# Expert pipeline of the MoE stage: order of the second-to-last unit's down projection and combine, the overflow block, and the last paired unit

A Trainium2 kernel in Tile, reviewed for correctness before it was run.

## The reference

~~~python
import math
import jax
import jax.numpy as jnp
from jax import lax
import numpy as np
D_MODEL = 1024
BATCH = 1
SEQ = 256
DEPTH = 1
N_HEADS_A = 8
HEAD_DIM_A = 64
WIDTH_A = N_HEADS_A * HEAD_DIM_A
KV_RANK = 256
N_HEADS_IDX = 8
HEAD_DIM_IDX = 64
TOPK_MAX = 256
Q_BLOCK = 128
N_BUCKETS = 32
MAX_DISTANCE = 128
N_HEADS_M = 4
HEAD_DIM_M = 128
WIDTH_M = N_HEADS_M * HEAD_DIM_M
CONV_WIDTH = 4
CHUNK = 64
N_GROUPS = 4
EXPERTS_PER_GROUP = 4
N_EXPERTS = N_GROUPS * EXPERTS_PER_GROUP
TOP_K_EXP = 2
D_EXPERT = 512
LN_EPS = 1e-5
ALPHA = (2.0 * DEPTH) ** 0.25
BETA = (8.0 * DEPTH) ** -0.25
IN_SPLITS = (
    WIDTH_A,
    KV_RANK,
    N_HEADS_IDX * HEAD_DIM_IDX,
    HEAD_DIM_IDX,
    N_HEADS_IDX,
    2 * WIDTH_M,
    WIDTH_M,
    N_HEADS_M,
    N_HEADS_M,
    WIDTH_M,
    D_MODEL,
    D_MODEL,
)
D_IN = sum(IN_SPLITS)
kernel_name = "hybrid_dsa_mlstm_hmoe_deepnorm"
def split_cols(h):
    idx = np.cumsum(IN_SPLITS)[:-1].tolist()
    return jnp.split(h, idx, axis=-1)
def layer_norm(x, g, b):
    xf = x.astype(jnp.float32)
    mu = jnp.mean(xf, axis=-1, keepdims=True)
    var = jnp.mean(jnp.square(xf - mu), axis=-1, keepdims=True)
    return ((xf - mu) * lax.rsqrt(var + LN_EPS) * g + b).astype(x.dtype)
def rms_norm(x, g):
    xf = x.astype(jnp.float32)
    return (xf * lax.rsqrt(jnp.mean(xf * xf, axis=-1, keepdims=True) + LN_EPS) * g).astype(x.dtype)
def t5_bucket(dist):
    max_exact = N_BUCKETS // 2
    d = jnp.maximum(dist, 0)
    ratio = jnp.log(jnp.maximum(d, 1).astype(jnp.float32) / max_exact) / math.log(MAX_DISTANCE / max_exact)
    large = jnp.minimum(max_exact + (ratio * (N_BUCKETS - max_exact)).astype(jnp.int32), N_BUCKETS - 1)
    return jnp.where(d < max_exact, d, large)
def causal_conv(u, w, b):
    out = lax.conv_general_dilated(
        u, w[:, None, :], window_strides=(1,), padding=[(CONV_WIDTH - 1, 0)],
        dimension_numbers=("NWC", "WIO", "NWC"), feature_group_count=u.shape[-1])
    return out + b
def dsa_attention(q, c_kv, q_idx, k_idx, w_idx, w_uk, w_uv, rel_bias):
    B, S = q.shape[0], q.shape[1]
    topk = min(TOPK_MAX, S // 4)
    n_blk = S // Q_BLOCK
    key_pos = jnp.arange(S)
    q_lat = jnp.einsum("bshd,rhd->bshr", q, w_uk) * (HEAD_DIM_A ** -0.5)
    def block(i):
        t0 = i * Q_BLOCK
        qi = lax.dynamic_slice_in_dim(q_idx, t0, Q_BLOCK, axis=1)
        wi = lax.dynamic_slice_in_dim(w_idx, t0, Q_BLOCK, axis=1)
        ql = lax.dynamic_slice_in_dim(q_lat, t0, Q_BLOCK, axis=1)
        qpos = t0 + jnp.arange(Q_BLOCK)
        dots = jnp.einsum("bthd,bsd->bths", qi, k_idx)
        score = jnp.einsum("bth,bths->bts", wi, jax.nn.relu(dots)).astype(jnp.float32)
        causal = key_pos[None, :] <= qpos[:, None]
        score = jnp.where(causal[None], score, -jnp.inf)
        _, sel = lax.top_k(score, topk)
        valid = sel <= qpos[None, :, None]
        c_sel = jax.vmap(lambda c, ix: c[ix])(c_kv, sel)
        logits = jnp.einsum("bthr,btkr->bthk", ql, c_sel).astype(jnp.float32)
        bias = rel_bias[t5_bucket(qpos[None, :, None] - sel)].astype(jnp.float32)
        logits = logits + jnp.moveaxis(bias, -1, 2)
        logits = jnp.where(valid[:, :, None, :], logits, -jnp.inf)
        p = jax.nn.softmax(logits, axis=-1).astype(c_sel.dtype)
        return jnp.einsum("bthk,btkr->bthr", p, c_sel)
    o_lat = lax.map(block, jnp.arange(n_blk))
    o_lat = jnp.moveaxis(o_lat, 0, 1).reshape(B, S, N_HEADS_A, KV_RANK)
    return jnp.einsum("bshr,rhd->bshd", o_lat, w_uv)
def mlstm(q, k, v, i_pre, f_pre):
    B, S, NH, D = q.shape
    NC = S // CHUNK
    f32 = jnp.float32
    def to_chunks(a):
        a = a.astype(f32).reshape((B, NC, CHUNK) + a.shape[2:])
        return jnp.moveaxis(a, 3, 1)
    qc, kc, vc = to_chunks(q), to_chunks(k) * (D ** -0.5), to_chunks(v)
    ic, fc = to_chunks(i_pre), to_chunks(f_pre)
    log_f = jax.nn.log_sigmoid(fc)
    bcum = jnp.cumsum(log_f, axis=-1)
    b_last = bcum[..., -1]
    causal = jnp.tril(jnp.ones((CHUNK, CHUNK), dtype=bool))
    logD = jnp.where(causal, bcum[..., :, None] - bcum[..., None, :] + ic[..., None, :], -jnp.inf)
    log_w_end = b_last[..., None] - bcum + ic
    m_loc = jnp.max(log_w_end, axis=-1)
    w_end = jnp.exp(log_w_end - m_loc[..., None])
    C_loc = jnp.einsum("bncs,bncsk,bncsv->bnckv", w_end, kc, vc)
    n_loc = jnp.einsum("bncs,bncsk->bnck", w_end, kc)
    def step(carry, inp):
        C, n, m = carry
        Cl, nl, ml, bl = inp
        m_new = jnp.maximum(bl + m, ml)
        a = jnp.exp(bl + m - m_new)
        c = jnp.exp(ml - m_new)
        C_new = a[..., None, None] * C + c[..., None, None] * Cl
        n_new = a[..., None] * n + c[..., None] * nl
        return (C_new, n_new, m_new), (C, n, m)
    init = (jnp.zeros((B, NH, D, D), f32), jnp.zeros((B, NH, D), f32), jnp.zeros((B, NH), f32))
    xs = (jnp.moveaxis(C_loc, 2, 0), jnp.moveaxis(n_loc, 2, 0),
          jnp.moveaxis(m_loc, 2, 0), jnp.moveaxis(b_last, 2, 0))
    _, (C_prev, n_prev, m_prev) = lax.scan(step, init, xs)
    C_prev = jnp.moveaxis(C_prev, 0, 2)
    n_prev = jnp.moveaxis(n_prev, 0, 2)
    m_prev = jnp.moveaxis(m_prev, 0, 2)
    log_inter = bcum + m_prev[..., None]
    m_j = jnp.maximum(log_inter, jnp.max(logD, axis=-1))
    w_inter = jnp.exp(log_inter - m_j)
    s = jnp.einsum("bncjd,bncsd->bncjs", qc, kc) * jnp.exp(logD - m_j[..., None])
    num = jnp.einsum("bncjs,bncsv->bncjv", s, vc) + \
        w_inter[..., None] * jnp.einsum("bncjk,bnckv->bncjv", qc, C_prev)
    den = jnp.sum(s, axis=-1) + w_inter * jnp.einsum("bncjk,bnck->bncj", qc, n_prev)
    h = num / jnp.maximum(jnp.abs(den), jnp.exp(-m_j))[..., None]
    h = jnp.transpose(h, (0, 2, 3, 1, 4)).reshape(B, S, NH, D)
    return h.astype(q.dtype)
def token_mixer(x, w_in, conv_w, conv_b, kv_norm_g, w_uk, w_uv, rel_bias, b_i, b_f,
                mh_norm_g, w_up_a, w_up_m, w_out):
    B, S, _ = x.shape
    h = x @ w_in
    (q_a, c_kv, q_idx, k_idx, w_idx, qk_m, v_m, i_m, f_m, o_m, g_a, g_m) = split_cols(h)
    c_kv = rms_norm(c_kv, kv_norm_g)
    o_a = dsa_attention(q_a.reshape(B, S, N_HEADS_A, HEAD_DIM_A), c_kv,
                        q_idx.reshape(B, S, N_HEADS_IDX, HEAD_DIM_IDX), k_idx, w_idx,
                        w_uk, w_uv, rel_bias).reshape(B, S, WIDTH_A)
    qk_m = jax.nn.silu(causal_conv(qk_m, conv_w, conv_b))
    q_m, k_m = jnp.split(qk_m, 2, axis=-1)
    hd = (B, S, N_HEADS_M, HEAD_DIM_M)
    h_m = mlstm(q_m.reshape(hd), k_m.reshape(hd), v_m.reshape(hd), i_m + b_i, f_m + b_f)
    h_m = jax.nn.sigmoid(o_m.reshape(hd)) * rms_norm(h_m, mh_norm_g)
    h_m = h_m.reshape(B, S, WIDTH_M)
    y = jax.nn.sigmoid(g_a) * (o_a @ w_up_a) + jax.nn.sigmoid(g_m) * (h_m @ w_up_m)
    return y @ w_out
def hier_moe(x, w_grp, b_grp, w_rt, b_rt, w_gate, w_up, w_down):
    B, S, D = x.shape
    t = x.reshape(-1, D)
    grp_prob = jax.nn.softmax((t @ w_grp + b_grp).astype(jnp.float32), axis=-1)
    g_w, g_idx = lax.top_k(grp_prob, 1)
    exp_logits = (t @ w_rt + b_rt).astype(jnp.float32).reshape(-1, N_GROUPS, EXPERTS_PER_GROUP)
    in_grp = jnp.take_along_axis(exp_logits, g_idx[:, :, None], axis=1)[:, 0]
    e_logit, e_idx = lax.top_k(in_grp, TOP_K_EXP)
    e_w = jax.nn.softmax(e_logit, axis=-1) * g_w
    glob = g_idx * EXPERTS_PER_GROUP + e_idx
    combine = jnp.sum(jax.nn.one_hot(glob, N_EXPERTS, dtype=jnp.float32) * e_w[..., None], axis=1)
    combine = combine.astype(t.dtype)
    out = jnp.zeros_like(t)
    for e in range(N_EXPERTS):
        hdn = jax.nn.silu(t @ w_gate[e]) * (t @ w_up[e])
        out = out + combine[:, e:e + 1] * (hdn @ w_down[e])
    return out.reshape(B, S, D)
def setup_inputs(seed: int = 0) -> dict:
    key = jax.random.key(seed)
    ks = jax.random.split(key, 26)
    n = lambda k, shape, s: jax.random.normal(k, shape, jnp.float32) * s
    L = DEPTH
    return {
        "x": n(ks[0], (BATCH, SEQ, D_MODEL), 1.0),
        "w_in": n(ks[1], (L, D_MODEL, D_IN), D_MODEL ** -0.5),
        "conv_w": n(ks[2], (L, CONV_WIDTH, 2 * WIDTH_M), CONV_WIDTH ** -0.5),
        "conv_b": n(ks[3], (L, 2 * WIDTH_M), 0.02),
        "kv_norm_g": 1.0 + n(ks[4], (L, KV_RANK), 0.02),
        "w_uk": n(ks[5], (L, KV_RANK, N_HEADS_A, HEAD_DIM_A), KV_RANK ** -0.5),
        "w_uv": n(ks[6], (L, KV_RANK, N_HEADS_A, HEAD_DIM_A), KV_RANK ** -0.5),
        "rel_bias": n(ks[7], (N_BUCKETS, N_HEADS_A), 0.5),
        "b_i": n(ks[8], (L, N_HEADS_M), 0.1),
        "b_f": jnp.linspace(3.0, 6.0, N_HEADS_M, dtype=jnp.float32)[None, :] + n(ks[9], (L, N_HEADS_M), 0.1),
        "mh_norm_g": 1.0 + n(ks[10], (L, N_HEADS_M, HEAD_DIM_M), 0.02),
        "w_up_a": n(ks[11], (L, WIDTH_A, D_MODEL), WIDTH_A ** -0.5),
        "w_up_m": n(ks[12], (L, WIDTH_M, D_MODEL), WIDTH_M ** -0.5),
        "w_out": n(ks[13], (L, D_MODEL, D_MODEL), BETA * D_MODEL ** -0.5),
        "ln1_g": 1.0 + n(ks[14], (L, D_MODEL), 0.02),
        "ln1_b": n(ks[15], (L, D_MODEL), 0.02),
        "w_grp": n(ks[16], (L, D_MODEL, N_GROUPS), D_MODEL ** -0.5),
        "b_grp": n(ks[17], (L, N_GROUPS), 0.01),
        "w_rt": n(ks[18], (L, D_MODEL, N_EXPERTS), D_MODEL ** -0.5),
        "b_rt": n(ks[19], (L, N_EXPERTS), 0.01),
        "w_gate": n(ks[20], (L, N_EXPERTS, D_MODEL, D_EXPERT), D_MODEL ** -0.5),
        "w_up": n(ks[21], (L, N_EXPERTS, D_MODEL, D_EXPERT), D_MODEL ** -0.5),
        "w_down": n(ks[22], (L, N_EXPERTS, D_EXPERT, D_MODEL), BETA * D_EXPERT ** -0.5),
        "ln2_g": 1.0 + n(ks[23], (L, D_MODEL), 0.02),
        "ln2_b": n(ks[24], (L, D_MODEL), 0.02),
    }
def reference(x, w_in, conv_w, conv_b, kv_norm_g, w_uk, w_uv, rel_bias, b_i, b_f,
              mh_norm_g, w_up_a, w_up_m, w_out, ln1_g, ln1_b, w_grp, b_grp, w_rt, b_rt,
              w_gate, w_up, w_down, ln2_g, ln2_b):
    for l in range(DEPTH):
        mix = token_mixer(x, w_in[l], conv_w[l], conv_b[l], kv_norm_g[l], w_uk[l], w_uv[l],
                          rel_bias, b_i[l], b_f[l], mh_norm_g[l], w_up_a[l], w_up_m[l], w_out[l])
        x = layer_norm(ALPHA * x + mix, ln1_g[l], ln1_b[l])
        ffn = hier_moe(x, w_grp[l], b_grp[l], w_rt[l], b_rt[l], w_gate[l], w_up[l], w_down[l])
        x = layer_norm(ALPHA * x + ffn, ln2_g[l], ln2_b[l])
    return x
_drawn_inputs = setup_inputs
def setup_inputs(seed=0):
    import zlib
    import numpy as np
    out = dict(_drawn_inputs(seed))
    spreads = {}
    factors = {'conv_b': 6.664,
     'kv_norm_g': 8.0,
     'b_i': 64.0,
     'mh_norm_g': 31.042,
     'b_grp': 25.476,
     'b_rt': 31.262,
     'ln2_g': 8.467,
     'ln2_b': 8.276}
    for name, (base, spread) in spreads.items():
        noise = np.random.default_rng([zlib.crc32(name.encode()), seed]).standard_normal(out[name].shape)
        drawn = base * np.exp(spread * noise) if base else spread * noise
        out[name] = jnp.asarray(drawn.astype(out[name].dtype))
    for name, factor in factors.items():
        out[name] = (out[name] * factor).astype(out[name].dtype)
    return out
~~~

## The kernel before

This version deadlocked:

~~~text
DeadlockException: Deadlock detected!
Tile we_3780 (needed by I-3738, BassTileConditionalBlock from kernel.py::1140) is waiting for a slot of tag 's13' of pool 'ring' (bufs=1); all of that tag's slots are held by we_3505.
Tile lnr2_4125 (needed by I-4126, InstDMACopy from kernel.py::1267) is waiting for a slot of tag 's21' of pool 'ring' (bufs=1); all of that tag's slots are held by we_3573.
If the tiles on a line above must be live at the same time, raise bufs= for their tag or give some of them another tag.
  line 1323, in kernel: with tile.TileContext(nc) as tc:
~~~

Parts that the change does not touch are left out, as marked.

~~~python
import math
from contextlib import ExitStack
import concourse.bass as bass
import concourse.tile as tile
from concourse import mybir
from concourse.masks import make_identity
from concourse._compat import with_exitstack
F32 = mybir.dt.float32
F32R = mybir.dt.float32r
BF16 = mybir.dt.bfloat16
I32 = mybir.dt.int32
AF = mybir.ActivationFunctionType
ALU = mybir.AluOpType
AX = mybir.AxisListType
P = 128
D = 1024
KC = D // P
S = 256
NB = S // P
TOPK = S // 4
HA = 8
HM = 4
NE = 16
NG = 4
NR = 24
CAP = 64
PLAN = ((128,), (64, 64), (32, 32, 32, 32), (32, 32, 32), (32, 32))
ORDER = (1, 2, 0, 3, 4)
PAIR = (32, 32)
CUTS = ((0, 512), (512, 320), (832, 192))
LAST = ((0, 0, 1024), (1, 0, 640), (1, 640, 384))
NSTAT = 4
EPS = 1e-5
ALPHA = 2.0 ** 0.25
NEG = -3.0e38
SENT = -3.39e38
MASKED = -1.0e30
NCST = 80
SLOT = 2048
RINGS = {"raw": (2, 3, 4), "split": (6, 7, 8, 9)}
X_PLACE = 24
UPS_PLACE = 10
YP_PLACES = (13, 17)
Y_PLACE = 18
APART = 3
KEPT = (Y_PLACE,)
NWARM = 8
# ... lines 48 to 50 left out
LOADS = {'qa1': 3, 'v0': 1, 'qk0': 1, 'qk2': 1, 'o1': 1, 'ua0': 2, 'ua1': 1, 'g0': 1, 'g1': 1, 'um0': 1, 'um1': 1, 'g4': 1, 'g5': 0, 'g7': 1, 'n0': 0, 'n1': 2, 'n2': 1, 'n3': 3}
POOLED = ("q1", "qk0", "qk1", "qk2", "qk3", "qa0", "qa1")
AHEAD = 2
@with_exitstack
def tile_layer(ctx: ExitStack, tc: tile.TileContext, x, w_in, cst, rows, toep, w_uk, w_uv,
               w_up_a, w_up_m, w_out, w_router, b_router, w_gate, w_up, w_down, out):
    nc = tc.nc
    PSUM = bass.MemoryType.PSUM
    cpool = ctx.enter_context(tc.tile_pool(name="cpool", bufs=1))
    wk = ctx.enter_context(tc.tile_pool(name="wk", bufs=1))
    ring = ctx.enter_context(tc.tile_pool(name="ring", bufs=1))
    ps_acc = ctx.enter_context(tc.tile_pool(name="ps_acc", bufs=3, space=PSUM))
    ps_tp = ctx.enter_context(tc.tile_pool(name="ps_tp", bufs=2, space=PSUM))
    ps_sm = ctx.enter_context(tc.tile_pool(name="ps_sm", bufs=3, space=PSUM))
    def slot(name, i, dt=F32):
        return ring.tile([P, SLOT], dt, tag=f"s{i}", name=name)
    def slot3(name, i, k, dt=F32):
        return slot(name, i, dt).rearrange("p (k n) -> p k n", k=k)
    def after(first, *then):
        for t in then:
            tc.add_manual_dep(t.ins, first.ins.name, mybir.DependencyInfo(mybir.DependencyClass.NoSync, mybir.DependencyReason.SCHED_ONLY),
# ... lines 72 to 75 left out
    def place(kind):
        i = turn[kind]
        turn[kind] += 1
        if kind == "we" and i >= len(rings[kind]):
            i = 0
            turn[kind] = 1
            rings[kind] = tuple(p for p in rings[kind] if p not in KEPT)
        return rings[kind][i % len(rings[kind])]
    def release(*places):
        rings["we"] += places
        room[0] += len(places)
    def acc_tile(name):
        return ps_acc.tile([P, 512], F32, tag="acc", name=name)
    def tp_tile(name):
        return ps_tp.tile([P, 512], F32, tag="tp", name=name)
    def sm_tile(name):
        return ps_sm.tile([P, 512], F32, tag="sm", name=name)
# ... lines 93 to 129 left out
    def load_upto(i):
        for m in order[:i + 1]:
            if m not in raws:
                load_piece(m)
    def was_split(nm):
# ... lines 135 to 144 left out
    cst_sb = cpool.tile([P, NCST], F32, name="cst_sb")
# ... lines 146 to 154 left out
    ident = cpool.tile([P, P], F32, name="ident")
    make_identity(nc, ident)
    tiny = cpool.tile([P, 1], F32, name="tiny")
# ... lines 158 to 161 left out
    identb = cpool.tile([P, P], BF16, name="identb")
    nc.gpsimd.tensor_copy(identb, ident)
    ones = cpool.tile([P, P], F32, name="ones")
    nc.gpsimd.memset(ones, 1.0)
    nhalf = cpool.tile([P, 8], F32, name="nhalf")
    nc.gpsimd.memset(nhalf, -0.5)
    before = cpool.tile([P, P], F32, name="before")
# ... lines 169 to 171 left out
    iota1 = cpool.tile([P, P], F32, name="iota1")
    nc.gpsimd.iota(iota1, pattern=[[1, P]], base=1, channel_multiplier=0, allow_small_or_imprecise_dtypes=True)
    iotae = cpool.tile([P, NE], F32, name="iotae")
    nc.gpsimd.iota(iotae, pattern=[[1, NE]], base=0, channel_multiplier=0, allow_small_or_imprecise_dtypes=True)
    gsel = cpool.tile([NE, 4, NE], F32, name="gsel")
# ... lines 177 to 187 left out
    caps = cpool.tile([P, NE], F32, name="caps")
# ... lines 189 to 194 left out
    split_log = []
    def split(raw, k, n, prev=(), pool=False):
        t = slot("split", place("split"), F32R)
        hi = t[:, :k * n].rearrange("p (k n) -> p k n", n=n)
        lo = t[:, SLOT - k * n:].rearrange("p (k n) -> p k n", n=n)
        a = nc.scalar.copy(hi, raw)
        b = (nc.gpsimd if pool else nc.vector).tensor_tensor(lo, raw, hi.bitcast(F32), op=ALU.subtract)
        if prev:
            after(prev[0], a)
            after(prev[1], b)
        split_log.append((a, b))
        return hi, lo
    def mm3(o, ah, al, bh, bl, start, stop, then=None):
        i = nc.tensor.matmul(o, ah, bh, start=start, stop=False)
        if then is not None:
            after(then, i)
        nc.tensor.matmul(o, ah, bl, start=False, stop=False)
# ... lines 212 to 273 left out
    def load_experts(count):
        count = min(count, room[0], len(pend))
        room[0] -= count
        for key, e, wi, i, hf in pend[:count]:
# ... lines 278 to 280 left out
            taken.append(place("we"))
            by_rows = wi == 2 and key != last_key
            v = slot3("we", taken[-1], 2 if by_rows else 4)
            src = (w[e] if isinstance(e, int) else w[bass.ds(e, 1)].rearrange("a d f -> (a d) f")).rearrange("(p k) f -> p k f", p=P)
# ... lines 285 to 299 left out
    def load_apart():
# ... lines 301 to 303 left out
        for k in range(4):
            v = wk.tile([P, 512], F32, tag=("w2", "w2b")[k // 2], name="weq", bufs=2)
# ... lines 306 to 316 left out
    def proj_T(nm, emit, first=None, each=None):
# ... lines 318 to 320 left out
        for m0 in range(0, n, P):
            m = min(P, n - m0)
            rows.append(m)
            hi, lo = split(raw(0, KC)[:, :, m0:m0 + m], KC, m, chain[7 if nm == "kq" else -1] if nm in ("kq", "q1", "q0") else scored[0] if nm == "qa1" else (), nm in POOLED and m0 > 0)
            if m0 + m == n:
                was_split(nm)
# ... lines 327 to 337 left out
    def proj_tok(nm, emit):
        raw, n = take(nm)
        ps = acc_tile("accK").rearrange("p (b n) -> p b n", b=NB) if n <= 256 else None
        ps = [ps[:, b, :] for b in range(NB)] if ps is not None else [acc_tile("accK")[:, :n] for b in range(NB)]
        kk = 4 if n <= 256 else 2
        parts = [split(raw(k0, kk), kk, n) for k0 in range(0, KC, kk)]
# ... lines 344 to 358 left out
    rstd = cpool.tile([P, NB], F32, name="rstd")
# ... lines 360 to 365 left out
    def emit_c(ps):
        sq = wk.tile([P, 2, S], F32, tag="w2", name="sq", bufs=2)
# ... lines 368 to 377 left out
    widT = wk.tile([72, S], F32, tag="hT", name="widT")
    wid = cpool.tile([P, NB, 8], F32, name="wid")
# ... lines 380 to 393 left out
    rb = wk.tile([P, S], F32, tag="oh", name="rb")
    dg = wk.tile([P, S], F32, tag="w2", name="dg", bufs=2)
# ... lines 396 to 423 left out
    for b in range(NB):
        K = (b + 1) * P
        sc = wk.tile([P, S], F32, tag="sc", name=f"sc{b}", bufs=2)[:, :K]
# ... lines 427 to 445 left out
    def select(b, between={}):
        K, sc = (b + 1) * P, scs[b]
        for i in range(TOPK // 8):
            m8 = wk.tile([P, 8], F32, tag="m8", name="m8", bufs=2)
# ... lines 450 to 453 left out
        mk = wk.tile([P, S], BF16, tag="mk", name=f"mk{b}", bufs=2)[:, :K]
# ... lines 455 to 484 left out
    def attend(b):
        K = (b + 1) * P
        nmx = wk.tile([P, HA], F32, tag="nmx", name=f"nmx{b}")
        sm = wk.tile([P, HA], F32, tag="smm", name=f"sm{b}")
        po = sm_tile(f"po{b}")
        for hq in range(2):
            L = a45[hq][:, 0:1024].rearrange("p (h k) -> p h k", h=4)[:, :, :K]
# ... lines 492 to 517 left out
        oa = wk.tile([P, 512], F32, tag="w2", name=f"oa{b}", bufs=2)
# ... lines 519 to 534 left out
    G = gsl[:, :HM * (S + P)].rearrange("p (h t) -> p h t", h=HM)
    mxp = wk.tile([64, S + 4], F32R, tag="w2", name="mxp", bufs=2)
# ... lines 537 to 617 left out
    hms = [wk.tile([P, HM, P], F32, tag="w2b", name=f"hm{b}", bufs=2) for b in range(NB)]
    def recall(b, hp):
# ... lines 620 to 626 left out
        st = wk.tile([P, 3, 2], F32, tag="st", name=f"st{b}{hp}", bufs=2)
# ... lines 628 to 635 left out
        for h2 in range(2):
            h = hp * 2 + h2
            nc.vector.scalar_tensor_tensor(hm[:, h, :], pn[:, h2, :P], st[:, 2, h2:h2 + 1], so[:, b, h * P:(h + 1) * P],
                                           op0=ALU.mult, op1=ALU.mult)
    def hm_parts(b, prev):
        hm = hms[b]
        pt = tp_tile(f"hmt{b}").rearrange("p (c t) -> p c t", c=4)
        for h in range(HM):
            after(prev, nc.tensor.transpose(pt[:, h, :], hm[:, h, :], ident))
        for h in range(HM):
            hi = hmT[:, 0, h, b * P:(b + 1) * P]
# ... lines 647 to 650 left out
    gbr = [wk.tile([8, P], F32, tag="mk", name="gbr", bufs=2) for _ in range(2)]
# ... lines 652 to 674 left out
    def gate_piece(i, first=None):
        def emit(ps, rows):
            gated[i] = wk.tile([P, 2, S], F32, tag="w2" if i < 4 else "w2b", name="gated", bufs=2)
# ... lines 678 to 720 left out
    wrs = wk.tile([P, KC, 2, NR], F32, tag="wrs", name="wrs")
# ... lines 722 to 724 left out
    br = wk.tile([1, 2, NR], F32, name="br")
# ... lines 726 to 730 left out
    wsum = wk.tile([P, 2, NR], F32, tag="hT", name="wsum")
# ... lines 732 to 735 left out
    rsum = wk.tile([P, 2, NR], F32, name="rsum")
    nc.vector.tensor_copy(rsum, psr)
    nc.vector.memset(rsum[:, 1, NG:8], NEG)
    mr = wk.tile([P, NB, 2, 8], F32, name="mr")
# ... lines 740 to 748 left out
    bst = wk.tile([P, NB, 3, 6], F32, name="bst")
    mv = wk.tile([P, NB, 2], F32, name="mv")
    nm = wk.tile([P, NB, 3], F32, name="nm")
    msk = wk.tile([P, NB, NE], F32, name="msk")
    cmb = wk.tile([P, NB, NE], F32, name="cmb")
    pm1 = wk.tile([P, NB, NE], F32, name="pm1")
# ... lines 755 to 759 left out
    def z_T(b, c0, w):
        pt = tp_tile(f"zt{b}{c0}")[:, :w].rearrange("p (k t) -> p k t", t=P)
        ts = [nc.tensor.transpose(pt[:, k, :], x_sb[:, b, c0 + k * P:c0 + (k + 1) * P], ident) for k in range(w // P)]
        if (b, c0 // 512) not in zTt:
            zTt[b, c0 // 512] = wk.tile([P, 4, P], F32, tag="w2b" if b else "w2", name="zT", bufs=2)
# ... lines 765 to 796 left out
    def route(b, pl_i):
# ... lines 798 to 802 left out
        lg = wk.tile([P, NR], F32, tag="lg", name=f"lg{b}", bufs=2)
        t = wk.tile([P, NR], F32, tag="lgt", name=f"lgt{b}", bufs=2)
        t_i = nc.vector.scalar_tensor_tensor(t, rsum[:, 0, :], nm[:, b, 1:2], pl, op0=ALU.mult, op1=ALU.add)
        nc.vector.scalar_tensor_tensor(lg, t, nm[:, b, 0:1], rsum[:, 1, :], op0=ALU.mult, op1=ALU.add)
        gg = wk.tile([P, 8], F32, tag="gg", name=f"gg{b}", bufs=2)
# ... lines 808 to 810 left out
        el = wk.tile([P, NG, 4], F32, tag="el", name=f"el{b}", bufs=2)
        elf = el.rearrange("p g e -> p (g e)")
        nc.vector.tensor_tensor(el, lg[:, 8:24].rearrange("p (g e) -> p g e", g=NG), gg[:, 0:NG].unsqueeze(2).to_broadcast([P, NG, 4]), op=ALU.add)
        m8 = wk.tile([P, 8], F32, tag="m8", name="m8r", bufs=2)
# ... lines 815 to 833 left out
    def weigh(b):
        lg, elf, m8, m = routed[b]
        sc4 = wk.tile([P, 8], F32, tag="sc4", name=f"sc4{b}", bufs=2)
# ... lines 837 to 874 left out
    xn = {(0, k0): wk.tile([P, 512], F32, tag="w2", name="xn", bufs=2) for k0 in (0, 4)}
# ... lines 876 to 902 left out
    OH = wk.tile([P, NB, 2 * P], F32R, tag="oh", name="oh")
    def first_onehot(b):
        return nc.vector.tensor_tensor(OH[:, b, :].rearrange("p (e j) -> p e j", e=NSTAT),
                                       iota1[:, :CAP].unsqueeze(1).to_broadcast([P, NSTAT, CAP]),
                                       pm1[:, b, 0:NSTAT].unsqueeze(2).to_broadcast([P, NSTAT, CAP]), op=ALU.is_equal)
    after(nm_i, first_onehot(0))
    ps_x = [(tp_tile if k < 2 else acc_tile)("pxf")[:, :2 * P] for k in range(4)]
    def first_gather(b, then=None):
        for k in range(4):
            for i, part in enumerate((x1h, x1l)):
                t = nc.tensor.matmul(ps_x[k], part[:, b, k * P:(k + 1) * P], OH[:, b, :], start=b + i == 0, stop=b + i == 2)
                if then is not None:
                    after(then, t)
                then = t
# ... lines 917 to 921 left out
    def runs(ws):
        o, q = [], 0
        for i, w in enumerate(ws):
            if i and ws[i - 1] == w:
                o[-1][1] += 1
            else:
# ... lines 928 to 930 left out
    def onehot(us):
        OH = wk.tile([P, NB, 2 * P], F32R, tag="oh", name="oh")
        for u, (key, es, ws, pm, cm) in enumerate(us):
            if ws == PAIR:
                for b in range(NB):
                    for i in range(2):
                        nc.vector.tensor_scalar(OH[:, b, i * 64:i * 64 + 64].rearrange("p (e j) -> p e j", e=2),
                                                iota1[:, :32].unsqueeze(1).to_broadcast([P, 2, 32]), pm[:, b, i:i + 1], None, op0=ALU.is_equal)
                continue
            for i, n, w, q in runs(ws):
                for b in range(NB):
                    nc.vector.tensor_tensor(OH[:, b, u * P + q:u * P + q + n * w].rearrange("p (e j) -> p e j", e=n),
                                            iota1[:, :w].unsqueeze(1).to_broadcast([P, n, w]),
                                            pm[:, b, i:i + n].unsqueeze(2).to_broadcast([P, n, w]), op=ALU.is_equal)
        return OH
    def scaled(xg, k, n, even, odd):
        return (nc.scalar.activation(xg[:, k, :n], even, AF.Identity, bias=ln1bq[:, k:k + 1], scale=ln1gq[:, k:k + 1]),
                nc.vector.tensor_scalar(xg[:, k + 1, :n], odd, ln1gq[:, k + 1:k + 2], ln1bq[:, k + 1:k + 2], op0=ALU.mult, op1=ALU.add))
    def gather(OH, n, kcs=range(KC), twice=False):
        def of(b):
            return OH[:, b, :2 * n].rearrange("p (e i j) -> p e i j", e=2, i=2)[:, :, 0, :] if twice else OH[:, b, :n]
        for k0 in kcs[::2]:
            ps = tp_tile("pxg").rearrange("p (k t) -> p k t", k=2)
# ... lines 954 to 965 left out
    def rows_of(unit):
        return P if unit[2] == PAIR else sum(unit[2])
    def back(OH, u, unit):
        cm, r = unit[4], rows_of(unit)
        us = slice(u * P, u * P + r)
        pt = tp_tile("poht")
        for b in range(NB):
            nc.tensor.transpose(pt[:r, b * P:(b + 1) * P], OH[:, b, us].bitcast(F32), ident)
        OHT = wk.tile([P, S], F32R, tag="sc", name="oht", bufs=2)[:r]
        nc.scalar.copy(OHT, pt[:r, :S])
        pc = sm_tile("pcw")
        for b in range(NB):
            nc.tensor.matmul(pc[:r, 0:len(unit[1])], OH[:, b, us].bitcast(F32), cm[:, b, :], start=b == 0, stop=b == 1)
        cw = wk.tile([P, 1], F32, tag="cw", name="cw", bufs=2)
        for i, ss, _ in [(i, slice(i * 64, i * 64 + 64), {}) for i in range(2)] if unit[2] == PAIR else slots(unit):
            nc.vector.tensor_copy(cw[ss, :], pc[ss, i:i + 1])
        return OHT, cw
# ... lines 983 to 1001 left out
    def gate(unit, u, psg=None):
        if unit[2] == PAIR:
            part = wk.tile([P, 512], F32, tag="w2", name="part", bufs=2)
            nc.scalar.copy(part, product_pair(unit, 0))
            psg = acc_tile("psg")
            nc.tensor.matmul(psg, fold, part, start=True, stop=True)
        elif psg is None:
            psg = acc_tile("psg")
            product(psg, unit, 0, u)
        sg = wk.tile([P, 512], F32, tag="w2", name="sg", bufs=2)[:rows_of(unit)]
        nc.scalar.activation(sg, psg[:rows_of(unit)], AF.Silu)
        return sg
    def up_h(unit, u, sg, cw):
        if unit[2] == PAIR:
            psu = product_pair(unit, 1)
        else:
            psu = acc_tile("psu")
            product(psu, unit, 1, u)
        r = rows_of(unit)
        h = wk.tile([P, 4, P], F32, tag="w2b", name="h", bufs=2)[:r]
        nc.vector.scalar_tensor_tensor(h.rearrange("p j q -> p q j"), psu[:r].rearrange("p (q j) -> p q j", j=4), cw[:r, 0:1],
                                       sg.rearrange("p (q j) -> p q j", j=4), op0=ALU.mult, op1=ALU.mult)
        return h
    def hidden_T(h, pair=False):
        r = h.shape[0]
        pt = tp_tile("pht").rearrange("p (j t) -> p j t", j=4)[:, :, :r]
        for j in range(4):
            if pair:
                nc.tensor.matmul(pt[:, j, :], h[:, j, :], fold, start=True, stop=True)
            else:
                nc.tensor.transpose(pt[:, j, :], h[:, j, :], ident[:r, :r])
        hT = wk.tile([P, 4, P], F32, tag="hT", name="hT")[:, :, :r]
        nc.scalar.copy(hT, pt)
        return hT
    def down_part(unit, hT, y, c0, n):
        nh, o = divmod(c0, 512)
        first = None
        psd = acc_tile("psd")[:, :n]
        for j in range(0, 4, 2):
            for e in range(2):
                for r in range(2):
                    q = e * 64 + r * 32
                    i = nc.tensor.matmul(psd[q:q + 32, :], hT[:, j + r, q:q + 32], wtiles[unit[0], 2, e, nh][j + r][:, o:o + n],
                                         start=j == 0, stop=j == 2, tile_position=(0, q))
                    first = first or i
        nc.scalar.copy(y[:, c0:c0 + n], psd)
        return first, i
    def y_parts(y, psd, c0, n):
        ys = slice(c0, c0 + n)
        r = y.shape[0]
        nc.scalar.copy(y[:, 0, ys], psd[:r])
        nc.vector.tensor_tensor(y[:, 1, ys], psd[:r], y[:, 0, ys].bitcast(F32), op=ALU.subtract)
    def combine_part(y, OHT, b, c0, n):
        ys = slice(c0, c0 + n)
        pc = sm_tile("pcomb")[:, :n]
        parts = [(OHT[:, b * P:(b + 1) * P], y[:, i, ys]) for i in range(2)] if len(y.shape) == 3 else [(OHT[:, b * P:(b + 1) * P].bitcast(F32), y[:, ys])]
        i = [nc.tensor.matmul(pc, o, v, start=i == 0, stop=i == len(parts) - 1) for i, (o, v) in enumerate(parts)]
        nc.vector.tensor_tensor(acc[:, b, ys], acc[:, b, ys], pc, op=ALU.add)
        return i
    def y_tile():
        return slot("y", Y_PLACE, F32R).rearrange("p (i n) -> p i n", i=2)
    def down(unit, h):
        hT, y = hidden_T(h), y_tile()[:rows_of(unit)]
        psd = [acc_tile("psd") for _ in range(2)]
        for hf in range(2):
            for nh in range(2):
                for j in range(hf * 2, hf * 2 + 2):
                    for i, ss, kw in slots(unit):
                        nc.tensor.matmul(psd[nh][ss, :], hT[:, j, ss], wtiles[unit[0], 2, i, hf][j % 2][:, nh * 512:nh * 512 + 512],
                                         start=j == 0, stop=j == 3, **kw)
                if hf:
                    y_parts(y, psd[nh], nh * 512, 512)
            consumed(len(unit[1]))
        return y
    def combine(y, OHT):
        for nh in range(2):
            for b in range(NB):
                combine_part(y, OHT, b, nh * 512, 512)
    first = [("u0", (0, 1), (CAP, CAP), pm1[:, :, 0:2], cmb[:, :, 0:2]), ("u1", (2, 3), (CAP, CAP), pm1[:, :, 2:4], cmb[:, :, 2:4])]
    oh_i = first_onehot(1)
    after(oh_i, xlow(1, 2, 4))
    first_gather(1)
    xg_i = [scaled(xg, k, 2 * P, ps_x[k], ps_x[k + 1]) for k in (0, 2)]
    after(xg_i[1][0], hi_i[-1])
    psg0 = acc_tile("psg")
    psg_i = product(psg0, first[0], 0, 0, (0,))
    crow = wk.tile([P, NE], F32, name="crow")
    pcnt = sm_tile("pcnt")
    for b in range(NB):
        nc.tensor.matmul(pcnt[:, 0:NE], ones, msk[:, b, :], start=b == 0, stop=b == 1)
    for b in range(NB):
        nc.tensor.matmul(pcnt[0:NE, 32:33], msk[:, b, :], ones[:, 0:1], start=b == 0, stop=b == 1)
    after(xg_i[0][1], nc.vector.tensor_copy(crow, pcnt[:, 0:NE]))
    pmx = wk.tile([NE, 4, NE], F32, name="pmx")
    ccol = wk.tile([NE, 4], F32, name="ccol")
    nc.vector.tensor_copy(ccol[:, 0:1], pcnt[0:NE, 32:33])
    nc.vector.scalar_tensor_tensor(pmx[:, 0, :], crow[0:NE, :], ccol[:, 0:1], gsel[:, 0, :], op0=ALU.is_gt, op1=ALU.mult)
    nc.vector.scalar_tensor_tensor(pmx[:, 1, :], crow[0:NE, :], ccol[:, 0:1], gsel[:, 1, :], op0=ALU.is_equal, op1=ALU.mult)
    nc.vector.tensor_tensor(pmx[:, 0, :], pmx[:, 0, :], pmx[:, 1, :], op=ALU.add)
    nc.vector.tensor_tensor(pmx[:, 0, :], pmx[:, 0, :], gsel[:, 2, :], op=ALU.add)
    nc.vector.tensor_reduce(ccol[:, 1:2], pmx[:, 0, :], AX.X, ALU.add)
    perm_i = nc.vector.tensor_scalar(pmx[:, 2, :], iotae[0:NE, :], ccol[:, 1:2], None, op0=ALU.is_equal)
    perm = pmx[:, 2, :]
    pid = sm_tile("pid")
    after(psg_i, nc.tensor.matmul(pid[0:1, 0:NE], gsel[:, 3, 0:1], perm, start=True, stop=True))
    eid = wk.tile([1, NE], I32, name="eid")
    eid_i = nc.vector.tensor_copy(eid, pid[0:1, 0:NE])
    eidf = wk.tile([1, NE], F32, name="eidf")
    nc.vector.tensor_copy(eidf, pid[0:1, 0:NE])
    regs = [nc.values_load(eid[0:1, q:q + 1], engines=[mybir.EngineType.SP], min_val=0, max_val=NE - 1,
                           skip_runtime_bounds_check_because="a permutation of the experts") for q in range(NSTAT, NE)]
    regs = dict(zip(range(NSTAT, NE), regs))
    pend.extend(loads_in_order([("u0", (0, 1)), ("u1", (2, 3))] + [(f"u{q}", tuple(regs[e] for e in range(q, q + n))) for q, n, ws in groups], 2))
    x1_i = xlow(1, 4, KC)
    after(perm_i, x1_i)
    after(x1_i, eid_i)
    load_experts(room[0])
    gbp = wk.tile([64, S + 8], F32R, tag="wrs", name="gbp")
    gbs, pick8 = gbp[:, :S], gbp[:, S:]
    for i in range(2):
        after(x1_i, nc.vector.tensor_tensor(gbs[:, i * P:i * P + P], ident[0:64], ident[0:64], op=ALU.subtract))
    after(x1_i, nc.vector.tensor_tensor(pick8, ident[0:64, 0:8], ident[0:64, 32:40], op=ALU.add))
    for i in range(2):
        cs = slice(i * P, i * P + P)
        after(x1_i, nc.vector.tensor_copy(gbs[0:8, cs], gbr[i]))
        nc.vector.tensor_tensor(gbs[32:40, cs], gbr[i], gbs[0:8, cs].bitcast(F32), op=ALU.subtract)
    xg_i = gather(OH, 2 * P, range(4, KC))
    product(psg0, first[0], 0, 0, (1,))
    acc = x_sb
    for b in range(NB):
        after(xg_i, nc.scalar.activation(acc[:, b, :], x_sb[:, b, :], AF.Identity, bias=nm[:, b, 2:3], scale=nm[:, b, 0:1]))
    for b in range(NB):
        weigh(b)
    def beyond():
        assert not pend
        n_more = nc.values_load(nex[0:1, 0:1], min_val=0, max_val=2 * NE, skip_runtime_bounds_check_because="a sum of counts")
        item = wk.tile([P, 1], F32, tag="nmx", name="item")
        nc.gpsimd.memset(item, 0.0)
        with tc.If(n_more > 0):
            with tc.For_i(0, n_more, 1):
                sel, t = (wk.tile([P, NE], F32, tag="el", name=f"more{i}", bufs=2) for i in range(2))
                pmx2 = wk.tile([P, NB, 2, NE], F32, tag="mk", name="pmx2", bufs=2)
                pick = wk.tile([P, NB, 2, 1], F32, tag="gg", name="pick", bufs=2)
                base = wk.tile([P, 1], F32, tag="sc4", name="base", bufs=2)
                mid = wk.tile([1, 2], F32, tag="lg", name="mid", bufs=2)
                midi = wk.tile([1, 1], I32, tag="lgt", name="midi", bufs=2)
                nc.vector.tensor_scalar(t, since, item[:, 0:1], None, op0=ALU.is_le)
                nc.vector.scalar_tensor_tensor(sel, upto, item[:, 0:1], t, op0=ALU.is_gt, op1=ALU.mult)
                nc.vector.tensor_scalar(t, since, item[:, 0:1], -float(P), op0=ALU.subtract, op1=ALU.mult)
                nc.vector.tensor_tensor(t, t, caps, op=ALU.add)
                nc.vector.tensor_tensor(t, t, sel, op=ALU.mult)
                nc.vector.tensor_reduce(base, t, AX.X, ALU.add)
                nc.vector.tensor_tensor(t[0:1, :], eidf, sel[0:1, :], op=ALU.mult)
                nc.vector.tensor_reduce(mid[:, 0:1], t[0:1, :], AX.X, ALU.add)
                nc.vector.tensor_copy(midi, mid[:, 0:1])
                for b in range(NB):
                    for i in range(2):
                        nc.vector.tensor_tensor(pmx2[:, b, i, :], pmP[:, b, i, :], sel, op=ALU.mult)
                nc.vector.tensor_reduce(pick.rearrange("p b i e -> p (b i e)"), pmx2.rearrange("p b i e -> p (b i) e"), AX.X, ALU.add)
                nc.vector.tensor_scalar(pick[:, :, 0, 0], pick[:, :, 0, 0], base[:, 0:1], None, op0=ALU.subtract)
                e_more = nc.values_load(midi[0:1, 0:1], engines=[mybir.EngineType.SP], min_val=0, max_val=NE - 1,
                                        skip_runtime_bounds_check_because="an expert")
                unit = ("more", (e_more,), (P,), pick[:, :, 0, :], pick[:, :, 1, :])
                pend.extend(("more", e_more, wi, 0, hf) for wi in range(3) for hf in range(2))
                room[0] = len(pend)
                load_experts(len(pend))
                OH = onehot([unit])
                gather(OH, P)
                OHT, cw = back(OH, 0, unit)
                y = down(unit, up_h(unit, 0, gate(unit, 0), cw))
                combine(y, OHT)
                nc.vector.tensor_scalar(item, item, 1.0, None, op0=ALU.add)
    units = list(first)
    prev = waits = None
    NUNITS = 2 + len(groups)
    for n, unit in enumerate(units):
        if waits:
            if unit[2] == PAIR:
                combine(*waits)
                beyond()
            OH = onehot(units[n:n + 2])
            if unit[2] != PAIR:
                combine(*waits)
        OHT, cw = back(OH, n % 2, unit)
        if waits and unit[2] == PAIR:
            gather(OH, 64, twice=True)
        if waits:
            y = down(*prev[:2])
            if unit[2] != PAIR:
                gather(OH, 2 * P)
        sg = gate(unit, n % 2, psg0 if n == 0 else None)
        if prev and n % 2:
            y = down(*prev[:2])
        h = up_h(unit, n % 2, sg, cw)
        if n == 0:
            ptp = tp_tile("ptpm").rearrange("p (i t) -> p i t", i=2)
            pmT = wk.tile([NE, 2, S], F32, tag="hT", name="pmT")
            for b in range(NB):
                nc.tensor.transpose(ptp[0:NE, 0, b * P:(b + 1) * P], pm1[:, b, :], ident)
                nc.tensor.transpose(ptp[0:NE, 1, b * P:(b + 1) * P], cmb[:, b, :], ident)
            nc.vector.tensor_copy(pmT, ptp[0:NE])
            pmP = wk.tile([P, NB, 2, NE], F32, name="pmP")
            ppm = sm_tile("ppm")[:, :NB * 2 * NE].rearrange("p (b i e) -> p b i e", b=NB, i=2)
            for b in range(NB):
                for i in range(2):
                    nc.tensor.matmul(ppm[:, b, i, :], pmT[:, i, b * P:(b + 1) * P], perm, start=True, stop=True)
            nc.vector.tensor_copy(pmP, ppm)
            ext = wk.tile([P, 4, NE], F32, name="ext")
            over, blocks, upto, since = (ext[:, i, :] for i in range(4))
            cnt_b = wk.tile([NE, P], F32, tag="mk", name="cnt_b", bufs=2)
            nc.vector.tensor_scalar(cnt_b, ones[0:NE, :], ccol[:, 0:1], None, op0=ALU.mult)
            pcq = sm_tile("pcq")[:, 0:NE]
            nc.tensor.matmul(pcq, cnt_b, perm, start=True, stop=True)
            nc.vector.tensor_tensor(over, pcq, caps, op=ALU.subtract)
            nc.vector.tensor_scalar(blocks, over, 0.0, None, op0=ALU.is_gt)
            nc.vector.scalar_tensor_tensor(blocks, over, float(P), blocks, op0=ALU.is_gt, op1=ALU.add)
            nc.vector.tensor_tensor_scan(upto, blocks, blocks, 0.0, op0=ALU.add, op1=ALU.bypass)
            nc.vector.tensor_tensor(since, upto, blocks, op=ALU.subtract)
            nex = wk.tile([1, 1], I32, name="nex")
            nc.vector.tensor_copy(nex, upto[0:1, NE - 1:NE])
            for q, k, ws in groups:
                units.append((f"u{q}", tuple(regs[e] for e in range(q, q + k)), ws, pmP[:, :, 0, q:q + k], pmP[:, :, 1, q:q + k]))
            for nh in range(2):
                ns = slice(nh * 512, nh * 512 + 512)
                for i in range(2):
                    pgb = (sm_tile if i else tp_tile)("pgb")
                    for k in range(2):
                        r = i * 4 + nh * 2 + k
                        nc.tensor.matmul(pgb[:, k * S:(k + 1) * S], pick8[:, r:r + 1].to_broadcast([64, P]), gbs, start=True, stop=True)
                    for b in range(NB):
                        if i == 0:
                            nc.vector.scalar_tensor_tensor(acc[:, b, ns], acc[:, b, ns], ALPHA, pgb, op0=ALU.mult, op1=ALU.mult)
                        else:
                            nc.vector.scalar_tensor_tensor(acc[:, b, ns], pgb, ALPHA, acc[:, b, ns], op0=ALU.mult, op1=ALU.add)
            fold = wk.tile([P, P], F32, tag="wrs", name="fold")
            fv, iv = (t.rearrange("p (e r j) -> p e r j", e=2, r=2) for t in (fold, ident))
            for r in range(2):
                nc.vector.tensor_tensor(fv[:, :, r, :], iv[:, :, 0, :], iv[:, :, 1, :], op=ALU.add)
        waits = (y, prev[2]) if n % 2 and n + 1 < NUNITS else None
        if prev and not waits:
            combine(y, prev[2])
        prev = (unit, h, OHT)
    bst2 = wk.tile([P, NB, len(CUTS), 6], F32, name="bst2")
    def moments(b, i):
        c0, n = CUTS[i]
        nc.vector.bn_stats(bst2[:, b, i, :], acc[:, b, c0:c0 + n])
    unit, h, OHT = prev
    hT, y = hidden_T(h, True), slot("y", Y_PLACE)[:, :D]
    tail = []
    def last_part(i):
        tail.append(down_part(unit, hT, y, *CUTS[i]))
        if len(tail) > 1:
            after(tail[-2][-1], tail[-1][0])
    for i in range(len(CUTS)):
        if i == 0:
            last_part(0)
        if i + 1 < len(CUTS):
            last_part(i + 1)
        for b in range(NB):
            tail.append(combine_part(y, OHT, b, *CUTS[i]))
            after(tail[-2][-1], tail[-1][0])
        for b in range(NB):
            moments(b, i)
    lnr2 = slot3("lnr2", place("we"), 2)
    for i in range(2):
        nc.sync.dma_start(lnr2[:, i, :], rows[2 + i:3 + i, :].partition_broadcast(P))
    ov = out.rearrange("(b p) d -> p b d", p=P)
    for b in range(NB):
        nc.vector.bn_aggr(mv[:, b, :], bst2[:, b])
    nc.vector.tensor_scalar(nm[:, :, 0], mv[:, :, 1], EPS, None, op0=ALU.add)
    nc.gpsimd.tensor_tensor(nm[:, :, 0], nm[:, :, 0], nhalf[:, 0:NB], op=ALU.pow)
    nc.vector.tensor_scalar(nm[:, :, 1], mv[:, :, 0], -1.0, None, op0=ALU.mult)
    for b, c0, n in LAST:
        xs = acc[:, b, c0:c0 + n]
        nc.vector.scalar_tensor_tensor(xs, xs, nm[:, b, 1:2], lnr2[:, 0, c0:c0 + n], op0=ALU.add, op1=ALU.mult)
        nc.vector.scalar_tensor_tensor(xs, xs, nm[:, b, 0:1], lnr2[:, 1, c0:c0 + n], op0=ALU.mult, op1=ALU.add)
        nc.sync.dma_start(ov[:, b, c0:c0 + n], xs)
def _layout(p):
    import numpy as np
    p = {k: np.asarray(v) for k, v in p.items()}
    f = np.ascontiguousarray
    dist = np.maximum(P + np.arange(P)[:, None] - np.arange(S)[None, :], 0)
    ratio = np.log(np.maximum(dist, 1).astype(np.float32) / 16) / math.log(128 / 16)
    bucket = np.where(dist < 16, dist, np.minimum(16 + (ratio * 16).astype(np.int32), 31))
    cst = np.zeros((P, NCST), np.float32)
    cst[:, 0:32] = p["conv_w"][0].T.reshape(KC, P, 4).transpose(1, 0, 2).reshape(P, 32)
    cst[:, 32:40] = p["conv_b"][0].reshape(KC, P).T
    cst[:, 40:42] = p["kv_norm_g"][0].reshape(2, P).T
    cst[:, 42:46] = p["mh_norm_g"][0].T
    cst[:, 46:54] = p["ln1_g"][0].reshape(KC, P).T
    cst[:, 54:62] = p["ln1_b"][0].reshape(KC, P).T
    cst[0:4, 62] = p["b_i"][0]
    cst[0:4, 63] = p["b_f"][0]
    cst[:, 64:72] = p["ln1_g"][0].reshape(P, KC)
    cst[:, 72:80] = p["ln1_b"][0].reshape(P, KC)
    w_router = np.zeros((P, KC, NR), np.float32)
    w_router[:, :, 0:NG] = p["w_grp"][0].reshape(KC, P, NG).transpose(1, 0, 2)
    w_router[:, :, 8:] = p["w_rt"][0].reshape(KC, P, NE).transpose(1, 0, 2)
    b_router = np.zeros((1, NR), np.float32)
    b_router[0, 0:NG] = p["b_grp"][0]
    b_router[0, 8:] = p["b_rt"][0]
    return {
        "x": p["x"][0], "w_in": p["w_in"][0], "cst": cst,
        "rows": np.stack([p[k][0] for k in ("ln1_g", "ln1_b", "ln2_g", "ln2_b")]),
        "toep": f(p["rel_bias"][bucket].transpose(0, 2, 1)),
        "w_uk": p["w_uk"][0].reshape(256, 512), "w_uv": p["w_uv"][0].reshape(256, 512),
        "w_up_a": p["w_up_a"][0], "w_up_m": p["w_up_m"][0], "w_out": p["w_out"][0],
        "w_router": w_router, "b_router": b_router,
        "w_gate": p["w_gate"][0], "w_up": p["w_up"][0], "w_down": p["w_down"][0],
    }
def kernel(**inputs):
    import numpy as _np
    import concourse.bacc as _bacc
    from concourse.bass_utils import run_bass_kernel_spmd as _run
    nc = _bacc.Bacc("TRN2", target_bir_lowering=False, num_devices=1, dynamic_dma_scratch_size=1024)
    arrays, args = {}, {}
    for name, a in _layout(inputs).items():
        a = _np.ascontiguousarray(a)
        arrays[f"in_{name}_dram"] = a
        args[name] = nc.dram_tensor(f"in_{name}_dram", a.shape, mybir.dt.from_np(a.dtype), kind="ExternalInput").ap()
    args["out"] = nc.dram_tensor("out_dram", (S, D), F32, kind="ExternalOutput").ap()
    with tile.TileContext(nc) as tc:
        tile_layer(tc, **args)
    r = _run(nc, [arrays], core_ids=[0])
    return r.results[0]["out_dram"].reshape(1, S, D)
~~~

## The change

The overflow loop `beyond()` runs just before the last unit, a pair of 32-row experts, and borrows six weight slots of the ring. The change finishes the preceding unit first: its down projection and combine are emitted before `beyond()`, so its weight tiles have been read by the time the conditional block asks for their slots. The last unit's trip then only gathers, gates and multiplies up, with no leftover down projection or combine. All other trips keep their order.

~~~diff
--- before.py
+++ after.py
@@ -1177,19 +1177,19 @@
     for n, unit in enumerate(units):
         if waits:
             if unit[2] == PAIR:
                 combine(*waits)
+                combine(down(*prev[:2]), prev[2])
                 beyond()
             OH = onehot(units[n:n + 2])
             if unit[2] != PAIR:
                 combine(*waits)
         OHT, cw = back(OH, n % 2, unit)
         if waits and unit[2] == PAIR:
             gather(OH, 64, twice=True)
-        if waits:
+        elif waits:
             y = down(*prev[:2])
-            if unit[2] != PAIR:
-                gather(OH, 2 * P)
+            gather(OH, 2 * P)
         sg = gate(unit, n % 2, psg0 if n == 0 else None)
         if prev and n % 2:
             y = down(*prev[:2])
         h = up_h(unit, n % 2, sg, cw)
@@ -1237,9 +1237,9 @@
             fv, iv = (t.rearrange("p (e r j) -> p e r j", e=2, r=2) for t in (fold, ident))
             for r in range(2):
                 nc.vector.tensor_tensor(fv[:, :, r, :], iv[:, :, 0, :], iv[:, :, 1, :], op=ALU.add)
         waits = (y, prev[2]) if n % 2 and n + 1 < NUNITS else None
-        if prev and not waits:
+        if prev and not waits and unit[2] != PAIR:
             combine(y, prev[2])
         prev = (unit, h, OHT)
     bst2 = wk.tile([P, NB, len(CUTS), 6], F32, name="bst2")
     def moments(b, i):
~~~

## The check

The check is the build for the chip, then a run in the instruction-level simulator with its race detector on. The run must end, and the outputs must be finite and agree with the reference within bounds. The ways it can end:

A. it passes
B. a data race: two accesses to the same memory (SBUF, PSUM or DRAM) that nothing orders, a PSUM bank conflict among them
C. a semaphore race: a wait that different increments can meet, or an increment or clear that is not ordered with a wait and can change what the wait sees
D. deadlock or hang: instructions wait on each other for ever, whether the build finds the cycle, the simulator stops, or the run times out
E. NaN or inf turns up in an output or on the way
F. wrong values: finite, but they differ from the reference by more than the check allows
G. a read of memory that was never written or still holds another tile's data, or an access out of bounds
H. the build refuses the kernel: no space, an operand or instruction that the hardware rules do not allow, or a check of the builder such as low-precision accumulation
I. the chip stops the program with an error

## The review, before the run

**Trip trace.** `ORDER` gives seven units: u0, u1, (64,64), (32×4), (128,), (32×3) and PAIR, called U0 to U6 here.
- n=0 and n=1 are unchanged. n=2 and n=4 take the `elif waits` arm, which is the old code for a non-PAIR unit, and end with `combine(y, prev[2])`.
- n=5 runs `down` of U4 and sets `waits`.
- n=6 combines U4, then runs `combine(down(*prev[:2]), prev[2])` for U5, then `beyond()`, then gathers for U6. The guard `unit[2] != PAIR` skips the final combine, so U5 is added once. U6 goes to the tail. No unit is dropped or counted twice.

**Ring slots (greatest risk, the old failure).** Each expert has six half-loads, 96 in all.
- In consumption order, `up` of U5 is 72–77, `down` of U5 is 78–83, and U6 is 84–95. The load order is hidden, but it presumably follows consumption.
- The old report fits a ring of 20. The six "more" loads then reuse the slots of loads 76–81 and `lnr2` that of 82. The first blocked "more" tile would be the third, on load 78.
- Tile numbers agree. From `we_3505` (78), counting load 79, 44 gather steps, the 128-row unit's gate with loads 80 and 81, and four `up` matmuls gives exactly 3573 for load 82.
- So every slot that blocked belonged to U5's down weights. Their readers are now emitted before the `If`.
- U6's twelve tiles stay live across the block, but 12 + 6 + 1 = 19 fits in 20, so neither "more" nor `lnr2` touches them.

**Other tags the block needs.** The old message named only the first missing tile, so the later ones are checked here.
- `s18` (y, one buffer): y4, y5, the loop's y and the tail's y follow in code order. Each is read by its combine before the next is written.
- `hT` and `oh` (one buffer each): U5's `hT` ends with its `down`. The U4/U5 one-hot was last read by `back` at n=5.
- `sc` (two): OHT4 and OHT5 are both read before the block.
- `w2`, `w2b`, `cw`: sg5, h5 and cw5 have been consumed.
- `mk`, `el`, `gg`, `lg`, `lgt`, `sc4`: their earlier users ended in `route`, at `weigh` or at n=0.
- PSUM: `down` takes two of three `acc` banks and each part of the combine one `sm` bank, all drained before the block.

**`pend` and `room`.** `assert not pend` already held one step earlier in the old order. The extra `consumed` calls find an empty list, and `beyond` resets `room[0] = len(pend)`.

**Data reuse.** The loop overwrites `xg`, but U5's gate and up matmuls have already read it, and U6 gathers again after the loop. `OH` is rebuilt by `onehot(units[n:n + 2])` after the block.

**PAIR algebra.** The one-hot repeats each expert's 32 columns twice, and `twice=True` takes one copy.
- `fold` adds the two row halves of each expert and writes the sum to both. The gate is folded before Silu, and the linear `up` partial is folded in `hidden_T`.
- `down_part` splits the four chunks by `r`, and the repeated OHT sums the two halves.
- `CUTS` yields offsets 0, 0 and 320 inside 512-column halves, all in range.
- The four output groups sit in different quadrants. The Trainium skill's PSUM page clears written-bits per bank and quadrant, so their start flags do not disturb each other.

**Numerics.** Only the order of additions into `acc` changes.

**Races.** All accesses to `acc`, `xg`, `y` and the weight tiles are tracked by Tile. The change adds no manual dependency.

**Least trust.** The conditional block sits before U6 while U6's twelve loads may still be in flight, and the previous version never got as far as a run. The hidden `product_pair`, `consumed` and load ordering could hold a second fault, but nothing visible points to one.

A 0.76, B 0.02, C 0.02, D 0.08, E 0.01, F 0.04, G 0.02, H 0.04, I 0.01

Forecast: A.

## The result

The version read memory that it had not written, or went out of bounds.

~~~text
RuntimeError: Attempt to read data for sbuf tensor oh_3416 (id: 326) accessed memory that's potentially conflicting with
  - oh_3079 (line 932, id: 281)
~~~

## The repair

A later version passed the same check. Against the failing version:

~~~diff
--- before.py
+++ after.py
@@ -1182,19 +1182,19 @@
                 beyond()
             OH = onehot(units[n:n + 2])
             if unit[2] != PAIR:
                 combine(*waits)
         OHT, cw = back(OH, n % 2, unit)
         if waits and unit[2] == PAIR:
             gather(OH, 64, twice=True)
         elif waits:
             y = down(*prev[:2])
-            gather(OH, 2 * P)
+            gather(OH, P + rows_of(units[n + 1]))
         sg = gate(unit, n % 2, psg0 if n == 0 else None)
         if prev and n % 2:
             y = down(*prev[:2])
         h = up_h(unit, n % 2, sg, cw)
         if n == 0:
             ptp = tp_tile("ptpm").rearrange("p (i t) -> p i t", i=2)
             pmT = wk.tile([NE, 2, S], F32, tag="hT", name="pmT")
             for b in range(NB):
                 nc.tensor.transpose(ptp[0:NE, 0, b * P:(b + 1) * P], pm1[:, b, :], ident)
~~~

## Why

**The fault.** The one-hot tile is `OH = wk.tile([P, NB, 2 * P], F32R, tag="oh", name="oh")`. It has 256 columns per token block and shares a single slot with every other `oh` tile. `onehot(us)` writes a non-PAIR unit only over its own width, in columns `u * P + q:u * P + q + n * w`. The reader on the non-PAIR arm is `gather(OH, 2 * P)`, which takes `OH[:, b, :n]` with n = 256, whatever was written.

**The arithmetic.** `PLAN` in the order of `ORDER` puts (64, 64), (32, 32, 32, 32), (128,), (32, 32, 32) and `PAIR` after u0 and u1.

- Trip n=2 builds the one-hot for (64, 64) and (32, 32, 32, 32). Columns 0–127 and 128–255 are all written, so the gather of 256 is covered.
- Trip n=4 builds it for (128,) and (32, 32, 32). The first fills columns 0–127. The second fills 3 × 32 = 96 columns, 128–223. Columns 224–255 of both blocks are not written in this tile, and the gather still reads 256.

**The message.** Line 932 is the allocation inside `onehot`, so the earlier owner `oh_3079` came from a call of `onehot` and not from the static one-hot. The calls in code order are n=2, n=4, the overflow loop, n=6.

The overflow loop writes 128 columns and reads `gather(OH, P)`. Trip n=6 writes two runs of 64 columns and reads 128. Only n=4 reads more than it wrote, so `oh_3416` is its tile and `oh_3079` is the tile of n=2. The 32 columns per block left over in the reused slot still belong to `oh_3079`, and the simulator refuses the read.

**Not introduced by the change.** `gather(OH, 2 * P)` stands in the version before it too. That version stopped with a deadlock at the build, so the line had not been simulated there. This version's failure is no longer a deadlock, and the repaired version keeps the new order of `down`, `combine` and `beyond()` and passes. The reordering therefore did remove the deadlock.

**The repair.** Its only changed line is `gather(OH, P + rows_of(units[n + 1]))`. At n=2 `rows_of` gives 128, so the width stays 256. At n=4 it gives 96, so the width is 224, exactly what `onehot` wrote.

It is a cure and not a mask: the read of foreign columns is gone, and no filler write was added to quiet the check. It relies on the narrow unit being second in its pair and the first unit filling 128 columns, which holds for this plan.

**Not settled.** The bodies of `groups`, `product`, `slots` and part of `gather` are left out. That the outputs do not depend on gathering the 32 extra columns follows from the later pass, in which they are no longer gathered for this pair, and not from a line that can be read.

## On a chip

Probably no harm on a chip: the slot would hold the finite one-hot values of trip n=2, and they would yield 32 extra gathered columns beyond the 96 that the unit owns. `back` limits its reads of the one-hot to `rows_of(unit)`, and `gate` and `up_h` do the same with the product, but the body of `product` is left out. This rests on the code alone; nothing was run on a chip.

## The review in hindsight

The statement "n=2 and n=4 take the `elif waits` arm, which is the old code for a non-PAIR unit" is true, but the review stopped there: old code was taken as proven code. The review itself noted that "the previous version never got as far as a run", but kept that doubt for the hidden helpers and did not turn it on the visible line `gather(OH, 2 * P)`.

The needed numbers were already in its first paragraph: U4 is (128,) and U5 is (32×3). Setting 128 + 96 = 224 written columns against the 256 read would have shown the gap.

For the `oh` tile of U4 and U5 the review checked only its lifetime: "The U4/U5 one-hot was last read by `back` at n=5." For that tile it did not compare the extent written by `onehot` with the extent read by `gather`, and case G got 0.02.

The work on the deadlock was sound in its conclusion: the reordering removed it.

## What to carry to other kernels

When a change lets a kernel get past a build failure, treat every line behind that failure as untested, including lines the change only moves. For a tile allocated at its largest size and filled by pieces of variable width, compare the columns written with the columns read on each trip, with the real widths. In a slot that is used again, the part left unwritten still belongs to an earlier tile or was never written, and the simulator can stop at a fixed-width read that reaches it even if nobody uses the result.
